# A change to a kernel

A Trainium2 kernel in Tile. Each change is traced through the code before it is run; then its result is given, and at the end why.

## The inputs

From the reference program:

~~~python
D_MODEL = 1024
BATCH = 1
SEQ = 512
DEPTH = 2
CHUNK = 64
N_MEM = 256
D_MIX = D_MODEL
D_A = D_MIX // 2
D_B = D_MIX - D_A
HGRN_KDIM = 128
HGRN_HEADS = D_A // HGRN_KDIM
HGRN_VDIM = D_A // HGRN_HEADS
POOL_WINDOWS = (2, 4, 8, 16)
POOL_GROUPS = len(POOL_WINDOWS)
POOL_CH = D_B // POOL_GROUPS
D_IN = 4 * D_A + D_B
D_FF = ((8 * D_MODEL // 3) + 127) // 128 * 128
XA_HEADS = 4
XA_HEAD_DIM = D_MODEL // XA_HEADS
EPS = 1e-6
kernel_name = 'hymba_hgrn2_pool_macaron_memxattn'
_drawn_inputs = setup_inputs
def setup_inputs(seed: int = 0) -> dict:
    key = jax.random.key(seed)
    ks = jax.random.split(key, 24)
    f32 = jnp.float32
    def nrm(k, shape, scale):
        return jax.random.normal(k, shape, f32) * scale
    def gain(k, shape):
        return 1.0 + 0.1 * jax.random.normal(k, shape, f32)
    L, D, F = DEPTH, D_MODEL, D_FF
    return {
        'x': nrm(ks[0], (BATCH, SEQ, D), 1.0),
        'mem': nrm(ks[1], (BATCH, N_MEM, D), 1.0),
        'ffn1_norm': gain(ks[2], (L, D)),
        'ffn1_w1': nrm(ks[3], (L, D, F), D ** -0.5),
        'ffn1_w3': nrm(ks[4], (L, D, F), D ** -0.5),
        'ffn1_w2': nrm(ks[5], (L, F, D), F ** -0.5),
        'mix_norm': gain(ks[6], (L, D)),
        'w_in': nrm(ks[7], (L, D, D_IN), D ** -0.5),
        'lb_logits': nrm(ks[8], (L, D_A), 1.0),
        'hgrn_norm': gain(ks[9], (L, D_A)),
        'pool_w': nrm(ks[10], (L, POOL_GROUPS, POOL_CH, POOL_CH), POOL_CH ** -0.5),
        'pool_scale': gain(ks[11], (L, D_B)),
        'w_out': nrm(ks[12], (L, D_MIX, D), D_MIX ** -0.5),
        'xa_norm': gain(ks[13], (L, D)),
        'mem_norm': gain(ks[14], (L, D)),
        'xa_wq': nrm(ks[15], (L, D, D), D ** -0.5),
        'xa_wkv': nrm(ks[16], (L, D, 2 * D), D ** -0.5),
        'xa_wo': nrm(ks[17], (L, D, D), D ** -0.5),
        'ffn2_norm': gain(ks[18], (L, D)),
        'ffn2_w1': nrm(ks[19], (L, D, F), D ** -0.5),
        'ffn2_w3': nrm(ks[20], (L, D, F), D ** -0.5),
        'ffn2_w2': nrm(ks[21], (L, F, D), F ** -0.5),
        'final_norm': gain(ks[22], (D,)),
    }
def setup_inputs(seed=0):
    import zlib
    import numpy as np
    out = dict(_drawn_inputs(seed))
    spreads = {}
    factors = {'xa_norm': 4.622, 'mem_norm': 3.164}
    for name, (base, spread) in spreads.items():
        noise = np.random.default_rng([zlib.crc32(name.encode()), seed]).standard_normal(out[name].shape)
        drawn = base * np.exp(spread * noise) if base else spread * noise
        out[name] = __import__('jax').numpy.asarray(drawn.astype(out[name].dtype))
    for name, factor in factors.items():
        out[name] = (out[name] * factor).astype(out[name].dtype)
    return out
~~~

## The kernel

This version passes the check below. Parts that the changes do not touch are left out, as marked.

~~~python
from contextlib import ExitStack
import concourse.bass as bass
import concourse.tile as tile
from concourse import mybir
from concourse._compat import with_exitstack
F32 = mybir.dt.float32
F32R = mybir.dt.float32r
I32 = mybir.dt.int32
AF = mybir.ActivationFunctionType
ALU = mybir.AluOpType
AX = mybir.AxisListType
P = 128
D = 1024
T = 512
M = 256
L = 2
NK = D // P
NT = T // P
DA = 512
H = 4
FF = 2816
NJ = FF // P
EPS = 1e-6
# ... lines 24 to 31 left out
VROW = {}
# ... lines 33 to 37 left out
def trunk_kernel(ctx: ExitStack, tc: tile.TileContext, ap: dict, out: bass.AP):
    nc = tc.nc
    pe, act, dve, pool = nc.tensor, nc.scalar, nc.vector, nc.gpsimd
    const = ctx.enter_context(tc.tile_pool(name="const", bufs=1))
    sp = ctx.enter_context(tc.tile_pool(name="sp", bufs=SLOTS))
    tp = ctx.enter_context(tc.tile_pool(name="tp", bufs=2))
    sm = ctx.enter_context(tc.tile_pool(name="sm", bufs=3))
    pacc = ctx.enter_context(tc.tile_pool(name="pacc", bufs=4, space=bass.MemoryType.PSUM))
    pp = ctx.enter_context(tc.tile_pool(name="pp", bufs=4, space=bass.MemoryType.PSUM))
    def acc_tile():
        return pacc.tile([P, 512], F32, tag="acc", name="acc")
    def ps_tile():
        return pp.tile([P, 512], F32, tag="ps", name="ps")
# ... lines 51 to 55 left out
    def split(hi, lo, src, scale=None):
# ... lines 57 to 62 left out
    def mm3(o, a, b, start, stop, more=False):
        pe.matmul(o, a[0], b[0], start=start, stop=False, skip_group_check=more)
        pe.matmul(o, a[0], b[1], start=False, stop=False, skip_group_check=more)
        pe.matmul(o, a[1], b[0], start=False, stop=stop, skip_group_check=more)
    class Weights:
        SPLIT, LOAD = 5, 7
# ... lines 69 to 80 left out
        def ahead(self, i, n):
# ... lines 82 to 86 left out
        def load(self, i):
            if i in self.raw or i in self.hl:
                return
            if len(self.src[i]) == 2:
                c1, c2 = self.src[i]
                s1, t1 = s_tile([P, NK, P], F32, "wsum"), s_tile([P, NK, P], F32, "raw")
# ... lines 93 to 100 left out
            src, a, b = self.src[i]
            t = s_tile([P, 1024], F32, "raw")
            tv = t[:, :a * b].rearrange("p (a b) -> p a b", b=b)
            nc.sync.dma_start(tv, src)
            self.raw[i] = t
        def cut(self, i):
# ... lines 107 to 110 left out
            if len(self.src[i]) == 2:
# ... lines 112 to 117 left out
                yield
                h1, l1 = pair()
                split(h1, l1, s1)
                yield
                s2 = s_tile([P, 1024], F32, "wsum")
                dve.tensor_tensor(s2[:, :512], s1[:, 512:], a11, op=ALU.add)
                dve.tensor_tensor(s2[:, 512:], s2[:, :512], a12, op=ALU.add)
                yield
                h2, l2 = pair()
                split(h2, l2, s2)
                yield
# ... lines 129 to 133 left out
                yield
                return
            _, a, b = self.src[i]
            hi, lo = s_tile([P, 1024], F32R, "whi"), s_tile([P, 1024], F32R, "wlo")
            n = a * b
            split(hi[:, :n], lo[:, :n], raw[:, :n])
            self.hl[i] = tuple(t[:, :n].rearrange("p (a b) -> p a b", b=b) for t in (hi, lo))
            yield
        def step(self):
            while self.todo:
                if next(self.todo[0], self) is self:
                    self.todo.pop(0)
                else:
                    return
        def half(self, i, c, what):
            src, a, b = self.src[i]
            if i not in self.raw:
                self.raw[i] = s_tile([P, 1024], F32, "raw")
                self.hl[i] = tuple(s_tile([P, NK, P], F32R, x) for x in ("whi", "wlo"))
            t = self.raw[i].rearrange("p (a b) -> p a b", b=b)[:, 4 * c:4 * c + 4]
            if what == "load":
                nc.sync.dma_start(t, src[:, 4 * c:4 * c + 4])
            else:
                hi, lo = self.hl[i]
                split(hi[:, 4 * c:4 * c + 4], lo[:, 4 * c:4 * c + 4], t)
                if c:
                    self.raw.pop(i)
        def next(self):
            i = self.at
            self.at += 1
            while self.todo:
                self.step()
            block = len(self.src[i]) == 2
            near = any(len(x) == 2 for x in self.src[i:i + 4])
            ahead = [*self.ahead(i, 4 if near else self.SPLIT)]
            if i + 3 == len(self.src) - 1:
                ahead.append(i + 3)
            for j in ahead:
                if j not in self.hl:
                    self.todo.append(self.cut(j))
                    if not block or j == i:
                        while self.todo:
                            self.step()
            for j in self.ahead(i, self.LOAD):
                self.load(j)
            return self.hl.pop(i)
    def groups(nk, order=None):
# ... lines 181 to 186 stand in the diff
        for w1, w3, w2 in (("ffn1_w1", "ffn1_w3", "ffn1_w2"), ("ffn2_w1", "ffn2_w3", "ffn2_w2")):
            for lo, hi in PARTS:
                for j in range(lo, hi):
                    if j < PLAIN[2 * l + (w1 == "ffn2_w1")]:
                        wts.cols(ap[w1][l], j)
                        wts.cols(ap[w3][l], j)
                    elif j % 2 == 0:
                        wts.block(ap[w1][l], j)
                        wts.block(ap[w3][l], j)
                if hi == NJ and w1 == "ffn2_w1" and l == L - 1:
                    for k in [*range(lo, hi)] * 2:
                        wts.rows(ap[w2][l], k, 1, 0, D)
                else:
                    wts.project(ap[w2][l][lo * P:hi * P, :], hi - lo)
            if w1 == "ffn1_w1":
                for c in (4, 5, 6, 7, 0, 1, 2, 3, 12, 13, 14, 15):
                    wts.cols(ap["w_in"][l], c)
                for k in range(0, NK, 2):
                    wts.rows(ap["w_in_v"][l], k, 2, 0, DA)
                for g in POOL_ORDER:
                    wts.cols(ap["w_in"][l], 16 + g)
                wts.project(ap["w_out"][l], NK, MIX_OUT)
                for c in range(NK):
                    wts.cols(ap["xa_wk"][l], c)
                for c in range(NK):
                    wts.cols(ap["xa_wq"][l], c)
                for k in range(NK):
                    wts.rows(ap["xa_wv"][l], k, 1, 0, D)
                wts.project(ap["xa_wo"][l], NK)
    xall = const.tile([P, NK, T], F32, name="xall")
    xT = [xall[:, d] for d in range(NK)]
    vec = const.tile([P, NV], F32, name="vec")
    nc.scalar.dma_start(vec, ap["vec"])
    for c, ce, half in ((0, 1, 0), (1, 2, None), (2, 4, 1), (4, 6, None), (6, 8, None)):
        nc.sync.dma_start(xall[:, c:ce], ap["x"][:, c:ce])
        if half is not None:
            wts.half(0, half, "load")
            wts.half(1, half, "load")
    fixed = const.tile([P, P + 16 + 64 * len(MASKS)], F32, name="fixed")
    nc.sync.dma_start(fixed, ap["fixed"])
    ident = fixed[:, :P]
# ... lines 228 to 234 left out
    act.copy(ones_r, ones)
    nhalf = const.tile([P, 4], F32, name="nhalf")
    pool.memset(nhalf, -0.5)
# ... lines 238 to 240 left out
    lbt = const.tile([P, L, H], F32, name="lbt")
    olb = const.tile([P, L, H], F32, name="olb")
    def lower_bounds():
        at = VROW["lb_logits"]
        lg = [vec[:, at + l * H:at + (l + 1) * H] for l in range(L)]
        lmx = sm.tile([P, H], F32, tag="lmx", name="lmx", bufs=1)
        le = sm.tile([P, L, H], F32, tag="le", name="le", bufs=1)
        lsum = sm.tile([P, H], F32, tag="lsum", name="lsum", bufs=1)
# ... lines 249 to 252 left out
        dve.tensor_tensor(lsum, le[:, 0], le[:, 1], op=ALU.add)
# ... lines 254 to 257 left out
        dve.tensor_tensor(lsum, le[:, 0], le[:, 1], op=ALU.add)
        dve.tensor_tensor(lbt[:, 1], lsum, le[:, 0], op=ALU.subtract)
        dve.tensor_scalar(olb, lbt, -1.0, 1.0, op0=ALU.mult, op1=ALU.add)
    memr = const.tile([P, M], F32, name="memr")
    def prepare_mem():
        mr = [s_tile([P, D], F32, "mraw") for _ in range(2)]
        for i in range(2):
            nc.sync.dma_start(mr[i], ap["mem"][i * P:(i + 1) * P, :])
        yield
        mss = sm.tile([P, 2], F32, tag="mss", name="mss", bufs=1)
# ... lines 268 to 276 left out
    def col_rsqrt(sq, inv, tag, tile=acc_tile):
        ps = tile()
# ... lines 279 to 282 left out
        col = sm.tile([P, NT], F32, tag=tag, name=tag)
        pool.tensor_tensor(col, v, nhalf, op=ALU.pow)
        return col
    def diagonals(col, n=NT):
# ... lines 287 to 300 left out
    class Norm:
        def __init__(self, gain, l, row=True, late=2, rest=2, far=4):
# ... lines 303 to 309 left out
        def add(self, d):
            self.part(d)
            self.square(d)
        def part(self, d):
            hi, lo = h_pair()
# ... lines 315 to 320 left out
                s = tp.tile([P, T], F32, tag="sq", name="sq", bufs=4)
# ... lines 322 to 331 left out
        def tick(self):
            self.ticks += 1
            if self.ticks == self.late:
                self.col = col_rsqrt(self.sq, 1.0 / D, "rcol")
                if self.row:
                    self.dg = diagonals(self.col)
            if self.ticks == self.late + self.rest and self.row:
                pr = col_to_row(self.dg)
                self.r = tp.tile([P, T], F32, tag="rrow", name="rrow", bufs=1)
                act.copy(self.r, pr)
                for fn in self.waiting:
                    fn()
# ... lines 344 to 348 left out
    def project(nk, parts, f, after, order=None, tiles=(ps_tile, acc_tile), between=()):
        gs = groups(nk, order)
        between = list(between)
        late = []
        for half in range(2):
            accs = [tiles[half]() for _ in range(4)]
            for gi, g in enumerate(gs):
                whl = wts.next()
                n = len(g)
                last = gi == len(gs) - 1
# ... lines 359 to 377 left out
    def col_matmul(ps, parts, n=T, tick=None):
        whl = wts.next()
        for k in range(NK):
            mm3(ps[:, :n], (whl[0][:, k, :], whl[1][:, k, :]), parts[k], start=k == 0, stop=k == NK - 1)
            if tick and k % 2:
                tick()
    HT = T // 2
    class Pairs:
# ... lines 386 to 390 left out
        def operands(self):
# ... lines 392 to 399 left out
            def cut(f, ts):
                hi, lo = self.b[f]
# ... lines 402 to 406 left out
            def sums(fn, a, b):
                t = s_tile([P, 4, HT], F32, "bsum")
                for i in range(2):
                    fn(t[:, 2 * i:2 * i + 2], a[i], b[i])
                return t
# ... lines 412 to 423 left out
            t1 = sums(less, b11, b12)
# ... lines 425 to 439 left out
            t3 = sums(less, b22, b12)
# ... lines 441 to 446 left out
        def product(self, ps, a, b, start):
            a, b = self.w[a], self.b[b]
            for k in range(4):
                mm3(ps[:, :HT], (a[0][:, k], a[1][:, k]), (b[0][:, k], b[1][:, k]), start=start and k == 0, stop=k == 3,
                    more=not start)
# ... lines 452 to 494 left out
    class Gate:
        def __init__(self):
            self.t = [tp.tile([P, T], F32, tag="gate", name="gate", bufs=4) for _ in range(2)]
        def add(self, i, half, ps, t):
            o = self.t[i][:, half * HT:(half + 1) * HT]
            dve.tensor_tensor(o, ps[:, :HT], t, op=ALU.add)
            if half:
                o = self.t[0] if i == 0 else o
                act.activation(o, o, AF.Silu, scale=-1.0 if i else 1.0)
        def done(self, ps):
            act.activation(self.t[1][:, :HT], ps[:, :HT], AF.Silu, scale=-1.0)
    class Up:
# ... lines 507 to 509 left out
            self.t = [tp.tile([P, T], F32, tag="up", name="up", bufs=3) for _ in range(2)]
        def add(self, i, half, ps, t):
            o = self.t[i][:, half * HT:(half + 1) * HT]
            dve.tensor_tensor(o, ps[:, :HT], t, op=ALU.add)
            if i:
                dve.scalar_tensor_tensor(o, o, -1.0, self.gate.t[1][:, HT:], op0=ALU.mult, op1=ALU.mult)
            elif half:
                dve.tensor_tensor(self.t[0], self.t[0], self.gate.t[0], op=ALU.mult)
                split(self.a[0][0], self.a[0][1], self.t[0])
# ... lines 519 to 521 left out
    def ffn(norm, plain, after, start=None, between=None):
# ... lines 523 to 532 left out
        for lo, hi in PARTS:
            a = []
            for j in range(lo, hi):
                if j >= plain:
                    ahl = s_tile([P, 2, T], F32R, "ahl")
                    a.append((ahl[:, 0], ahl[:, 1]))
                    if j % 2:
                        gate = Gate()
# ... lines 541 to 550 left out
                t1 = tp.tile([P, T], F32, tag="gate", name="t1", bufs=4)
# ... lines 552 to 556 left out
                if p3 is None:
                    p3 = ps_tile()
                    col_matmul(p3, norm.h, tick=norm.tick)
                t3 = tp.tile([P, T], F32, tag="up", name="t3", bufs=3)
                ahl = s_tile([P, 2, T], F32R, "ahl")
                def right(p3=p3, t1=t1, t3=t3, ahl=ahl):
                    dve.tensor_tensor(t3, p3, norm.r, op=ALU.mult)
                    pool.tensor_tensor(t3, t1, t3, op=ALU.mult)
                    split(ahl[:, 0], ahl[:, 1], t3)
# ... lines 566 to 568 left out
            for _ in operands:
                pass
            pairs.close()
            if hi == NJ and after is None:
                return a
            project(hi - lo, a, 0.5, after if hi == NJ else (lambda d: None), tiles=(acc_tile, ps_tile),
                    between=[lambda: next(between, None)] * 8 if between and hi == NJ else ())
    def mix(l, norm, mem, after):
        f = [s_tile([P, 2, T], F32, "f") for _ in range(2)]
        kg = [s_tile([P, 2, T], F32, "kg") for _ in range(2)]
        q = [s_tile([P, 2, T], F32, "q") for _ in range(2)]
        qf = [s_tile([P, 2, T], F32, "qf") for _ in range(2)]
        atd = [s_tile([P, 2, NT, P], F32, "atd") for _ in range(2)]
        pw = s_tile([P, 4, P], F32, "pw")
        nc.sync.dma_start(pw, ap["pool_w"][l])
        for h in range(H):
            ps = ps_tile()
            col_matmul(ps, norm.h, tick=norm.tick)
            def forget(h=h, ps=ps):
                z = tp.tile([P, T], F32, tag="gate", name="z", bufs=4)
                sn = tp.tile([P, T], F32, tag="up", name="sn", bufs=3)
                dve.tensor_tensor(z, ps, norm.r, op=ALU.mult)
                act.activation(sn, z, AF.Sigmoid, scale=-1.0)
                act.activation(z, z, AF.Sigmoid)
                dve.tensor_scalar(f[h // 2][:, h % 2], z, olb[:, l, h:h + 1], lbt[:, l, h:h + 1], op0=ALU.mult, op1=ALU.add)
                dve.tensor_scalar(kg[h // 2][:, h % 2], sn, olb[:, l, h:h + 1], None, op0=ALU.mult)
            norm.then(forget)
        r = norm.r
        for h in range(H):
            ps = ps_tile()
            col_matmul(ps, norm.h)
            dve.tensor_tensor(q[h // 2][:, h % 2], ps, r, op=ALU.mult)
            pool.tensor_tensor(qf[h // 2][:, h % 2], q[h // 2][:, h % 2], f[h // 2][:, h % 2], op=ALU.mult)
        last = []
        def products(a, b):
            t = tp.tile([P, T], F32, tag="sq", name="qk", bufs=4)
            hl = s_tile([P, 2, T], F32R, "qkp")
            pool.tensor_tensor(t if len(a.shape) == 2 else t.rearrange("p (h n) -> p h n", h=2), a, b, op=ALU.mult)
            split(hl[:, 0], hl[:, 1], t)
            return hl
# ... lines 609 to 611 left out
        def place(g, m, rows):
            o = atd[g].rearrange("p h i (b e j) -> p (h i) b e j", e=2, j=m)[:, :, :, 1, :]
            src = rows.rearrange("p (x b j) -> p x b j", x=2 * NT, j=m)
            mk = masks[m].rearrange("p (o b j) -> p o b j", o=1, j=m).broadcast_to([P, 2 * NT, 64 // m, m])
            dve.copy_predicated(o, mk, src)
        keys = [None, None]
        def first_halves(g, m):
            keys[g] = tp.tile([P, T], F32, tag="sq", name="keys", bufs=4)
            src = kg[g].rearrange("p h (b e j) -> p h b e j", e=2, j=m)[:, :, :, 0, :]
            if m > 4:
                act.copy(keys[g].rearrange("p (h b j) -> p h b j", h=2, j=m), src)
                return
            for hh in range(2):
                dst = keys[g][:, hh * HT:(hh + 1) * HT].rearrange("p (i j b) -> p i b j", i=NT, j=m)
                act.copy(dst, src[:, hh].rearrange("p (i b) j -> p i b j", i=NT))
        spreads = [s_tile([P, 2, T], F32, "spread") for _ in range(2)]
        for t in spreads:
            pool.memset(t, 0.0)
        spread = {m: spreads[i % 2] for i, m in enumerate((2, 4, 8, 16))}
        packed = [None]
        def dense(g, m):
            ps = ps_tile()
            for hh in range(2):
                for i in range(NT):
                    c = hh * HT + i * 64
                    b = qf[g][:, hh, i * P:(i + 1) * P].rearrange("p (b e j) -> p b e j", e=2, j=m)[:, :, 1, :]
                    pe.matmul(ps[0:64, c:c + 64], keys[g][:, c:c + 64], b, start=True, stop=True)
            if m == 32:
# ... lines 640 to 646 stand in the diff
            act.copy(packed[0][:, g], ps[0:64])
            if g == 1:
                n = max(m, 64 // m)
                for x in range(64 // n):
                    rows = slice(x, P, 2 * m) if m <= 4 else slice(2 * m * x, 2 * m * x + m)
                    nc.scalar.dma_start(spread[m][rows], packed[0][x * n:(x + 1) * n])
        def levels():
            tot = f
            odd = [qf[g].rearrange("p h (n e) -> p h n e", e=2)[:, :, :, 1] for g in range(2)]
            even = [kg[g].rearrange("p h (n e) -> p h n e", e=2)[:, :, :, 0] for g in range(2)]
            near = [[products(q[g][:, hh], kg[g][:, hh]) for hh in range(2)] + [products(odd[g], even[g])] for g in range(2)]
            yield
# ... lines 659 to 664 stand in the diff
                            ps = ps_tile()
                            column_sums(ps, near[g][hh])
                            dve.tensor_tensor(atd[g][:, hh], ps.rearrange("p (i t) -> p i t", t=P),
                                              ident.rearrange("p (o t) -> p o t", o=1).broadcast_to([P, NT, P]), op=ALU.mult)
                            yield
# ... lines 670 to 686 stand in the diff
                    tx = tot[g].rearrange("p h (b e) -> p (h b) e", e=2)
                    dve.tensor_tensor(kv[:, :, 0, :], kv[:, :, 0, :], tx[:, :, 1:2].broadcast_to([P, 2 * nb, m]), op=ALU.mult)
                    dve.tensor_tensor(qv[:, :, 1, :], qv[:, :, 1, :], tx[:, :, 0:1].broadcast_to([P, 2 * nb, m]), op=ALU.mult)
                    nt_ = s_tile([P, 2, nb], F32, "tot") if m == 1 else sm.tile([P, 2, nb], F32, tag=f"tot{m}", name="tot", bufs=2)
                    dve.tensor_tensor(nt_, tv[:, :, :, 0], tv[:, :, :, 1], op=ALU.mult)
# ... lines 692 to 748 stand in the diff
            wh, wl = wts.next()
            for e in range(2):
                k = 2 * k2 + e
                for i in range(NT):
# ... lines 753 to 759 stand in the diff
        pts = {}
# ... lines 761 to 767 stand in the diff
            dve.tensor_tensor(u[:, 16:], ps, r, op=ALU.mult)
            src, dst, w_ = u, sa, 1
            while w_ < win:
                pool.tensor_tensor(dst[:, 16:], src[:, 16:], src[:, 16 - w_:16 + T - w_], op=ALU.add)
                src, dst = dst, (sb if dst is sa else sa)
                w_ *= 2
            pt = tp.tile([P, T], F32, tag="gate" if g % 2 else "up", name="pt", bufs=4 if g % 2 else 3)
            dve.scalar_tensor_tensor(pt, src[:, 16:], 1.0 / win, u[:, 16:], op0=ALU.mult, op1=ALU.subtract)
# ... lines 776 to 782 stand in the diff
            hi, lo = h_pair()
            split(hi, lo, ps, scale=vcol("pool_scale", l, g))
            parts[4 + g] = (hi, lo)
        o = [None] * H
        def read(h):
            g, hh = h // 2, h % 2
            ps = ps_tile()
            for i in range(NT):
                sl = slice(i * P, (i + 1) * P)
                pe.matmul(ps[:, sl], atd[g][:, hh, i], v[i // 2][:, i % 2, h * P:(h + 1) * P], start=True, stop=i == 0)
                if i:
                    pe.matmul(ps[:, sl], qf[g][:, hh, sl], st[g][:, hh, i - 1], start=False, stop=True)
            sq = tp.tile([P, T], F32, tag="sq", name="osq", bufs=4)
            act.activation(sq, ps, AF.Square)
            ss = sm.tile([P, NT], F32, tag="oss", name="oss")
            dve.reduce_sum(ss, sq.rearrange("p (i d) -> p i d", d=P), axis=AX.X)
            dve.tensor_scalar(ss, ss, 1.0 / P, EPS, op0=ALU.mult, op1=ALU.add)
            col = sm.tile([P, NT], F32, tag="ocol", name="ocol")
            pool.tensor_tensor(col, ss, nhalf, op=ALU.pow)
            o[h] = tp.tile([P, T], F32, tag="gate" if h % 2 else "up", name="o", bufs=4 if h % 2 else 3)
            dve.tensor_tensor(o[h].rearrange("p (i d) -> p i d", d=P), ps.rearrange("p (i d) -> p i d", d=P),
                              col.rearrange("p (i o) -> p i o", o=1).broadcast_to([P, NT, P]), op=ALU.mult)
        def emit(h):
            ps = ps_tile()
            for i in range(NT):
                pe.transpose(ps[:, i * P:(i + 1) * P], o[h][:, i * P:(i + 1) * P], ident)
            t = tp.tile([P, T], F32, tag="sq", name="og", bufs=4)
            dve.scalar_tensor_tensor(t, ps, vcol("hgrn_norm", l, h), sg[h // 2][:, h % 2], op0=ALU.mult, op1=ALU.mult)
# ... lines 811 to 817 stand in the diff
        for k2 in range(NK // 2):
            mt = s_tile([P, 2, M], F32, "mt")
            nc.sync.dma_start(mt, ap["memT"][:, 2 * k2:2 * k2 + 2])
            yield
            dve.tensor_tensor(mt, mt, memr.rearrange("p (o m) -> p o m", o=1).broadcast_to([P, 2, M]), op=ALU.mult)
            t = s_tile([P, 2, 2, M], F32R, "mn")
            for e in range(2):
                k = 2 * k2 + e
                split(t[:, 0, e], t[:, 1, e], mt[:, e], scale=vcol("mem_norm", l, k))
                mn.append((t[:, 0, e], t[:, 1, e]))
            yield
    def xattn(l, norm, mn, after):
        kT = []
        for c in range(NK):
            ps = ps_tile()
            col_matmul(ps, mn, n=M)
            if c % 2 == 0:
                t = s_tile([P, 2, 2, M], F32R, "kT")
            split(t[:, 0, c % 2], t[:, 1, c % 2], ps[:, :M])
            kT.append((t[:, 0, c % 2], t[:, 1, c % 2]))
            if c % 3 == 2:
                norm.tick()
        qT = []
        for c in range(NK):
            ps = ps_tile()
            col_matmul(ps, norm.h)
            t = s_tile([P, 2, T], F32R, "qT")
            split(t[:, 0], t[:, 1], ps)
            qT.append((t[:, 0], t[:, 1]))
        sr = sm.tile([P, NT], F32, tag="sr", name="sr", bufs=2)
        dve.tensor_scalar(sr, norm.col, XSCALE, None, op0=ALU.mult)
        pr = []
        for i in range(NT):
            sl = slice(i * P, (i + 1) * P)
            pi = s_tile([P, XH, M], F32, "p")
            mx = sm.tile([P, XH], F32, tag="mx", name="mx")
            su = sm.tile([P, XH], F32, tag="su", name="su")
            for hp_ in range(2):
                ps = ps_tile()
                for hh in range(2):
                    h = 2 * hp_ + hh
                    for c in range(2):
                        x = qT[2 * h + c]
                        mm3(ps[:, hh * M:(hh + 1) * M], (x[0][:, sl], x[1][:, sl]), kT[2 * h + c], start=c == 0, stop=c == 1)
# ... lines 862 to 864 left out
                for hh in range(2):
                    h = 2 * hp_ + hh
                    act.activation(pi[:, h], ps[:, hh * M:(hh + 1) * M], AF.Exp, bias=mx[:, h:h + 1], scale=sr[:, i:i + 1],
                                   accum_out=su[:, h:h + 1])
# ... lines 869 to 872 left out
        v = [(s_tile([P, D], F32R, "vh"), s_tile([P, D], F32R, "vl")) for _ in range(2)]
        accs = [acc_tile() for _ in range(4)]
        for k in range(NK):
            wh, wl = wts.next()
            last = k == NK - 1
            for hf in range(2):
                cs = slice(hf * 512, (hf + 1) * 512)
                for i in range(2):
                    sl = slice(i * P, (i + 1) * P)
                    mm3(accs[2 * hf + i], (mn[k][0][:, sl], mn[k][1][:, sl]), (wh[:, 0, cs], wl[:, 0, cs]),
                        start=k == 0, stop=last)
                    if last:
                        split(v[i][0][:, cs], v[i][1][:, cs], accs[2 * hf + i])
        parts = []
        pT = {}
        def turn(h):
            pT[h] = []
            for mc in range(2):
                ps = ps_tile()
                for i in range(NT):
                    pe.transpose(ps[:, i * P:(i + 1) * P], pr[i][:, h, mc * P:(mc + 1) * P], ident)
                t = s_tile([P, 2, T], F32R, "pT")
                split(t[:, 0], t[:, 1], ps)
                pT[h].append((t[:, 0], t[:, 1]))
        def read(h):
            for dc in range(2):
                ps = acc_tile()
                cs = slice(h * 256 + dc * P, h * 256 + (dc + 1) * P)
                for mc in range(2):
                    mm3(ps, (v[mc][0][:, cs], v[mc][1][:, cs]), pT[h][mc], start=mc == 0, stop=mc == 1)
                hi, lo = h_pair()
                split(hi, lo, ps)
                parts.append((hi, lo))
        turn(0), turn(1), read(0), turn(2), read(1), turn(3), read(2), read(3)
        project(NK, parts, 1.0, after)
    def finish(a):
        n = len(a)
# ... lines 910 to 971 stand in the diff
        if d < 4:
            wts.half(d % 2, d // 2, "split")
# ... lines 974 to 990 stand in the diff
        mem = prepare_mem()
        next(mem)
        yield
        yield
        lower_bounds()
        yield
        yield from mem
    for l in range(L):
        nxt = Norm("mix_norm", l)
        if l == 0:
            ffn(norm, PLAIN[0], nxt.add, start=begin, between=early())
        else:
            ffn(norm, PLAIN[2], nxt.add)
        norm, nxt = nxt, Norm("xa_norm", l, row=False)
        mn = []
        mem = memory(l, mn)
        mix(l, norm, mem, nxt.add)
        for _ in mem:
            pass
        norm, nxt = nxt, Norm("ffn2_norm", l)
        xattn(l, norm, mn, nxt.add)
        norm = nxt
        if l + 1 < L:
            nxt = Norm("ffn1_norm", l + 1)
            ffn(norm, PLAIN[1], nxt.add)
            norm = nxt
        else:
            finish(ffn(norm, PLAIN[3], None))
def _layout(inputs):
    import numpy as np
    a = {n: np.asarray(v) for n, v in inputs.items()}
    def cols(w):
        return w.reshape(L, NK, P, -1, P).transpose(0, 3, 2, 1, 4)
    def parts(x):
        return x.T.reshape(NK, P, -1).transpose(1, 0, 2)
# ... lines 1026 to 1030 left out
    o["final_norm"] = a["final_norm"].reshape(1, D)
# ... lines 1032 to 1034 left out
    o["xa_wk"] = cols(a["xa_wkv"][:, :, :D])
    o["xa_wv"] = a["xa_wkv"][:, :, D:]
# ... lines 1037 to 1040 left out
def kernel(**inputs):
    import concourse.bacc as _bacc
    import concourse.tile as _tile
    from concourse.bass_utils import run_bass_kernel_spmd as _run
# ... lines 1045 to 1049 left out
    out = nc.dram_tensor("out_0_dram", (1, T, D), F32, kind="ExternalOutput").ap()
# ... lines 1051 to 1054 left out
~~~

## The check

Each version is built for the chip and then run in the instruction-level simulator with its race detector on. The run must end, and the outputs must be finite and agree with the reference within bounds. A version can fail by a data race, a semaphore race, a deadlock, NaN or inf, wrong values, a read of memory that it has not written, or a refusal by the build. The simulator fills memory that was never written with NaN and refuses most reads of bytes that still belong to an earlier tile. Tile gives a tile its slot at its first write; tiles of one tag take their slots in the order in which the code first writes them, while other ready work may be reordered; a deadlock over slots is found when the kernel is built.

## Change 1, to the kernel above

~~~diff
--- before.py
+++ after.py
@@ -181,6 +181,7 @@
         order = list(order or range(nk))
         return [order[i:i + 2] for i in range(0, nk, 2)]
     wts = Weights()
+    STEPS = (3, 4, 7, 8, 11, 12, 15, 22, 28, 34, 40, 45)
     MIX_OUT = [6, 7, 4, 5, 0, 1, 2, 3]
     POOL_ORDER = [3, 2, 1, 0]
     for l in range(L):
@@ -640,7 +641,7 @@
                 for b in range(2):
                     src = ps[b * 32:b * 32 + 32].rearrange("p (h i t) -> p h i t", h=2, i=NT)[:, :, :, b * 32:b * 32 + 32]
                     for hh in range(2):
-                        dve.tensor_copy(atd[g][b * 64:b * 64 + 32, hh, :, b * 64 + 32:b * 64 + 64], src[:, hh])
+                        act.copy(atd[g][b * 64:b * 64 + 32, hh, :, b * 64 + 32:b * 64 + 64], src[:, hh])
                 return
             if g == 0:
                 packed[0] = s_tile([64, 2, T], F32, "packed")
@@ -659,6 +660,19 @@
             for m in (1, 2, 4, 8, 16, 32, 64):
                 nb = T // (2 * m)
                 tots = [None, None]
+                if 1 < m <= 32:
+                    for g in range(2):
+                        dense(g, m)
+                elif m > 32:
+                    for g in range(2):
+                        ps = ps_tile()
+                        for hh in range(2):
+                            for i in range(NT):
+                                a = kg[g][:, hh, i * P:i * P + 64]
+                                b = qf[g][:, hh, i * P + 64:(i + 1) * P]
+                                pe.matmul(ps[0:64, (hh * NT + i) * 64:(hh * NT + i + 1) * 64], a, b, start=True, stop=True)
+                        act.copy(atd[g][0:64, :, :, 64:128].rearrange("p h i t -> p (h i) t"),
+                                 ps[0:64, :].rearrange("p (x t) -> p x t", t=64))
                 for g in range(2):
                     if m == 1:
                         for hh in range(2):
@@ -670,17 +684,6 @@
                         ps = ps_tile()
                         column_sums(ps, near[g][2])
                         place(g, m, ps)
-                    elif m <= 32:
-                        dense(g, m)
-                    else:
-                        ps = ps_tile()
-                        for hh in range(2):
-                            for i in range(NT):
-                                a = kg[g][:, hh, i * P:i * P + 64]
-                                b = qf[g][:, hh, i * P + 64:(i + 1) * P]
-                                pe.matmul(ps[0:64, (hh * NT + i) * 64:(hh * NT + i + 1) * 64], a, b, start=True, stop=True)
-                        dve.tensor_copy(atd[g][0:64, :, :, 64:128].rearrange("p h i t -> p (h i) t"),
-                                        ps[0:64, :].rearrange("p (x t) -> p x t", t=64))
                     tv = tot[g].rearrange("p h (b e) -> p h b e", e=2)
                     kv = kg[g].rearrange("p h (b e j) -> p (h b) e j", e=2, j=m)
                     qv = qf[g].rearrange("p h (b e j) -> p (h b) e j", e=2, j=m)
@@ -692,57 +695,49 @@
                     tots[g] = nt_
                     if m < 32:
                         first_halves(g, 2 * m)
-                    if g == 1 and 2 < m <= 32:
-                        for x in range(2):
-                            place(x, m // 2, spread[m // 2][:, x])
+                    if m == 1:
+                        yield
+                if 2 < m <= 32:
+                    for g in range(2):
+                        place(g, m // 2, spread[m // 2][:, g])
+                if m > 1:
                     yield
                 tot = tots
             last.extend(tot)
         st = [s_tile([P, 2, NT - 1, P], F32, "st") for _ in range(2)]
-        def states():
-            kt = {}
-            def turn(h):
-                ps = ps_tile()
-                for i in range(NT - 1):
-                    pe.transpose(ps[:, i * P:(i + 1) * P], kg[h // 2][:, h % 2, i * P:(i + 1) * P], ident)
-                kt[h] = tp.tile([P, T], F32, tag="sq", name="kt", bufs=4)
-                act.copy(kt[h][:, :(NT - 1) * P], ps[:, :(NT - 1) * P])
-            def carry(h):
-                g, hh = h // 2, h % 2
-                ps = ps_tile()
-                for i in range(NT - 1):
-                    sl = slice(i * P, (i + 1) * P)
-                    pe.matmul(ps[:, sl], kt[h][:, sl], v[i // 2][:, i % 2, h * P:(h + 1) * P], start=True, stop=True)
-                s = st[g][:, hh]
-                act.copy(s[:, 0], ps[:, :P])
-                for i in range(1, NT - 1):
-                    dve.scalar_tensor_tensor(s[:, i], s[:, i - 1], last[g][:, hh, i:i + 1], ps[:, i * P:(i + 1) * P],
-                                             op0=ALU.mult, op1=ALU.add)
-            for h in range(H):
-                turn(h)
-                yield
-                if h:
-                    carry(h - 1)
-                    yield
-            carry(H - 1)
-        def recurrent():
-            yield from levels()
-            yield from states()
-        lev = recurrent()
-        def step(n=1):
-            for _ in range(n):
-                next(lev, None)
-        step()
+        kt = {}
+        def turn(h):
+            ps = ps_tile()
+            for i in range(NT - 1):
+                pe.transpose(ps[:, i * P:(i + 1) * P], kg[h // 2][:, h % 2, i * P:(i + 1) * P], ident)
+            kt[h] = tp.tile([P, T], F32, tag="sq", name="kt", bufs=4)
+            act.copy(kt[h][:, :(NT - 1) * P], ps[:, :(NT - 1) * P])
+        def carry(h):
+            g, hh = h // 2, h % 2
+            ps = ps_tile()
+            for i in range(NT - 1):
+                sl = slice(i * P, (i + 1) * P)
+                pe.matmul(ps[:, sl], kt[h][:, sl], v[i // 2][:, i % 2, h * P:(h + 1) * P], start=True, stop=True)
+            s = st[g][:, hh]
+            act.copy(s[:, 0], ps[:, :P])
+            for i in range(1, NT - 1):
+                dve.scalar_tensor_tensor(s[:, i], s[:, i - 1], last[g][:, hh, i:i + 1], ps[:, i * P:(i + 1) * P],
+                                         op0=ALU.mult, op1=ALU.add)
+        lev = levels()
+        at = 0
+        def tick():
+            nonlocal at
+            at += 1
+            if at in STEPS:
+                next(lev)
+        next(lev)
         sg = [s_tile([P, 2, T], F32, "sg") for _ in range(2)]
         for h in range(H):
             ps = ps_tile()
-            col_matmul(ps, norm.h)
-            t1 = tp.tile([P, T], F32, tag="gate", name="gz", bufs=4)
-            t3 = tp.tile([P, T], F32, tag="up", name="gs", bufs=3)
+            col_matmul(ps, norm.h, tick=tick)
+            t1 = sg[h // 2][:, h % 2]
             dve.tensor_tensor(t1, ps, r, op=ALU.mult)
-            act.activation(t3, t1, AF.Sigmoid)
-            pool.tensor_tensor(sg[h // 2][:, h % 2], t1, t3, op=ALU.mult)
-            step(2)
+            act.activation(t1, t1, AF.Silu)
         v = [s_tile([P, 2, DA], F32, "v") for _ in range(2)]
         accs = [acc_tile() for _ in range(NT)]
         for k2 in range(NK // 2):
@@ -753,7 +748,7 @@
                     sl = slice(i * P, (i + 1) * P)
                     mm3(accs[i], (norm.h[k][0][:, sl], norm.h[k][1][:, sl]), (wh[:, e], wl[:, e]),
                         start=k == 0, stop=k == NK - 1)
-            step(1)
+                tick(), tick()
         for i in range(NT):
             dve.tensor_scalar(v[i // 2][:, i % 2], accs[i], norm.col[:, i:i + 1], None, op0=ALU.mult)
         parts = [None] * NK
@@ -761,7 +756,7 @@
         for g in POOL_ORDER:
             win = 2 ** (g + 1)
             ps = ps_tile()
-            col_matmul(ps, norm.h)
+            col_matmul(ps, norm.h, tick=tick)
             u, sa, sb = (s_tile([P, 16 + T], F32, x) for x in ("u", "sa", "sb"))
             for t in (u, sa, sb):
                 pool.memset(t[:, :16], 0.0)
@@ -776,7 +771,7 @@
             dve.tensor_tensor(pt[:, :win], src[:, 16:16 + win], cnt[:, :win], op=ALU.mult)
             dve.tensor_tensor(pt[:, :win], pt[:, :win], u[:, 16:16 + win], op=ALU.subtract)
             pts[g] = pt
-            step(2)
+        assert next(lev, None) is None
         def pooled(g):
             ps = ps_tile()
             pe.matmul(ps, pw[:, g], pts[g], start=True, stop=True)
@@ -811,7 +806,8 @@
             hi, lo = h_pair()
             split(hi, lo, t)
             parts[h] = (hi, lo)
-        step(2), pooled(3), step(), pooled(2), step(), pooled(1), step(), read(0), pooled(0), step(2), read(1), read(2), emit(0), read(3), emit(1)
+        pooled(3), turn(0), pooled(2), carry(0), turn(1), pooled(1), carry(1), turn(2), turn(3), pooled(0)
+        carry(2), read(0), carry(3), read(1), read(2), emit(0), read(3), emit(1)
         project(NK, parts, 1.0, after, order=MIX_OUT, tiles=(acc_tile, acc_tile),
                 between=[lambda: emit(2), lambda: emit(3), *[lambda: next(mem, None)] * 8])
     def memory(l, mn):
@@ -910,62 +906,79 @@
         gain = s_tile([P, D], F32, "gain")
         nc.scalar.dma_start(gain, ap["final_norm"].broadcast_to([P, D]))
         y = [s_tile([P, D], F32, "y") for _ in range(NT)]
-        ss = sm.tile([P, NT, 2], F32, tag="fss", name="fss", bufs=1)
+        ss = sm.tile([P, NT, 3], F32, tag="fss", name="fss", bufs=1)
         def turn(i):
             for hf in range(2):
                 ps = ps_tile()
                 for c in range(4):
                     pe.transpose(ps[:, c * P:(c + 1) * P], xT[hf * 4 + c][:, i * P:(i + 1) * P], ident)
                 act.copy(y[i][:, hf * 512:(hf + 1) * 512], ps)
+        def add(i, at, ps, lo, hi):
+            yi = y[i][:, lo:hi]
+            dve.scalar_tensor_tensor(yi, ps, 0.5, yi, op0=ALU.mult, op1=ALU.add)
+            sq = tp.tile([P, 512], F32, tag="sq", name="fsq", bufs=4)
+            act.activation(sq[:, :hi - lo], yi, AF.Square, accum_out=ss[:, i, at:at + 1])
+        def sums(i):
+            v = sm.tile([P, 1], F32, tag="fv", name="fv", bufs=4)
+            dve.tensor_tensor(v, ss[:, i, 0:1], ss[:, i, 1:2], op=ALU.add)
+            dve.tensor_scalar(v, v, 1.0 / D, EPS, op0=ALU.mult, op1=ALU.add)
+            return v
+        def scale(i, v, ahead=False):
+            y0, y1, sl = y[i][:, :512], y[i][:, 512:], slice(i * P, (i + 1) * P)
+            col = sm.tile([P, 1], F32, tag="fcol", name="fcol", bufs=4)
+            pool.tensor_tensor(col, v, nhalf[:, 0:1], op=ALU.pow)
+            if ahead:
+                act.activation(y0, y0, AF.Copy, scale=col)
+            else:
+                dve.scalar_tensor_tensor(y0, y0, col, gain[:, :512], op0=ALU.mult, op1=ALU.mult)
+            nc.scalar.dma_start(out[0, sl, :512], y0)
+            dve.scalar_tensor_tensor(y1, y1, col, gain[:, 512:], op0=ALU.mult, op1=ALU.mult)
+            nc.sync.dma_start(out[0, sl, 512:], y1)
         tiles = (acc_tile, ps_tile)
+        w = {}
+        def products(ps, i, js, lo, hi):
+            sl = slice(i * P, (i + 1) * P)
+            for j in js:
+                mm3(ps, (a[j][0][:, sl], a[j][1][:, sl]), (w[j][0][:, 0, lo:hi], w[j][1][:, 0, lo:hi]), start=j == 0, stop=j == n - 1)
         for half in range(2):
             mine = (2 * half, 2 * half + 1)
             accs = {(i, hf): tiles[half]() for i in mine for hf in range(2)}
-            w = {}
-            tail = [[n - 4, n - 3, n - 2, n - 1]] if half else [[j] for j in range(n - 4, n)]
-            for js in [[j] for j in range(n - 4)] + tail:
-                for j in js:
-                    w[j] = wts.next()
-                if not half and js[0] < NT:
-                    turn(js[0])
+            for j in range(n - 4 if half else n):
+                w[j] = wts.next()
+                if not half and j < 2:
+                    turn(j)
                 for i in mine:
-                    sl = slice(i * P, (i + 1) * P)
-                    final = half and i == mine[1]
                     for hf in range(2):
-                        cs = slice(hf * 512, (hf + 1) * 512)
-                        for j in js:
-                            mm3(accs[i, hf], (a[j][0][:, sl], a[j][1][:, sl]), (w[j][0][:, 0, cs], w[j][1][:, 0, cs]),
-                                start=j == 0, stop=j == n - 1)
-                        if js[-1] < n - 1:
-                            continue
-                        yi = y[i][:, cs]
-                        dve.scalar_tensor_tensor(yi, accs[i, hf], 0.5, yi, op0=ALU.mult, op1=ALU.add)
-                        sq = tp.tile([P, 512], F32, tag="sq", name="fsq", bufs=4)
-                        act.activation(sq, yi, AF.Square, accum_out=ss[:, i, hf:hf + 1])
-                        if not final:
-                            pool.tensor_tensor(yi, yi, gain[:, cs], op=ALU.mult)
-                    if js[-1] < n - 1:
-                        continue
-                    y0, y1 = y[i][:, :512], y[i][:, 512:]
-                    if final:
-                        dve.tensor_tensor(y0, y0, gain[:, :512], op=ALU.mult)
-                    v = sm.tile([P, 1], F32, tag="fv", name="fv")
-                    dve.tensor_tensor(v, ss[:, i, 0:1], ss[:, i, 1:2], op=ALU.add)
-                    dve.tensor_scalar(v, v, 1.0 / D, EPS, op0=ALU.mult, op1=ALU.add)
-                    col = sm.tile([P, 1], F32, tag="fcol", name="fcol")
-                    pool.tensor_tensor(col, v, nhalf[:, 0:1], op=ALU.pow)
-                    act.activation(y0, y0, AF.Copy, scale=col)
-                    nc.scalar.dma_start(out[0, sl, :512], y0)
-                    if final:
-                        dve.scalar_tensor_tensor(y1, y1, col, gain[:, 512:], op0=ALU.mult, op1=ALU.mult)
-                    else:
-                        dve.tensor_scalar(y1, y1, col, None, op0=ALU.mult)
-                    nc.sync.dma_start(out[0, sl, 512:], y1)
+                        products(accs[i, hf], i, [j], hf * 512, (hf + 1) * 512)
+                        if j == n - 1:
+                            add(i, hf, accs[i, hf], hf * 512, (hf + 1) * 512)
+                if half and j < 2:
+                    turn(2 + j)
+        i, k = 2, 3
+        js = range(n - 4, n)
+        for j in js:
+            w[j] = wts.next()
+        for hf in range(2):
+            products(accs[i, hf], i, js, hf * 512, (hf + 1) * 512)
+            add(i, hf, accs[i, hf], hf * 512, (hf + 1) * 512)
+            scale(hf, sums(hf))
+        products(accs[k, 0], k, js, 0, 512)
+        add(k, 0, accs[k, 0], 0, 512)
+        dve.tensor_tensor(y[k][:, :512], y[k][:, :512], gain[:, :512], op=ALU.mult)
+        scale(i, sums(i))
+        for q in range(2):
+            lo = 512 + 256 * q
+            products(accs[k, 1][:, 256 * q:256 * q + 256], k, js, lo, lo + 256)
+            add(k, 1 + q, accs[k, 1][:, 256 * q:256 * q + 256], lo, lo + 256)
+            if q == 0:
+                v = sums(k)
+        dve.tensor_scalar(v, ss[:, k, 2:3], 1.0 / D, v, op0=ALU.mult, op1=ALU.add)
+        scale(k, v, ahead=True)
     idle = ps_tile()
     def rest(n):
         for _ in range(n):
             pe.matmul(idle[:, :P], ones, ones, start=True, stop=True)
-    rest(13)
+    rest(11)
     norm = Norm("ffn1_norm", 0, late=1, rest=0, far=0)
     for d in range(NK):
         norm.part(d)
@@ -974,17 +987,13 @@
     def begin(norm):
         ps = [ps_tile(), ps_tile(), acc_tile(), acc_tile()]
         w = {}
-        for p, k2 in ((0, 0), (1, 0), (0, 1), (1, 1), (0, 2), (1, 2), (0, 3), (1, 3),
-                      (2, 0), (2, 1), (2, 2), (2, 3), (3, 0), (3, 1), (3, 2), (3, 3)):
+        for p, k in [(p, k) for k in range(NK) for p in range(2)] + [(p, k) for p in (2, 3) for k in range(NK)]:
             if p not in w:
                 w[p] = wts.next()
-            for k in (2 * k2, 2 * k2 + 1):
-                mm3(ps[p], (w[p][0][:, k], w[p][1][:, k]), norm.h[k], start=k == 0, stop=k == NK - 1)
-            if p < 2 and k2 < 3:
-                rest(2)
-            while norm.n < NK and p + k2 > 3:
+            mm3(ps[p], (w[p][0][:, k], w[p][1][:, k]), norm.h[k], start=k == 0, stop=k == NK - 1)
+            while norm.n < NK and p + k > 7:
                 norm.square(norm.n)
-            if p == 2 and k2 == 2:
+            if p == 2 and k == 5:
                 norm.tick()
         return ps
     def early():
~~~

### Trace

1. The diff, hunk by hunk.
 - `STEPS`: a tuple of 12 tick numbers.
 - `dense`, m == 32: the PSUM to `atd` copy moves from `dve.tensor_copy` to `act.copy`.
 - `levels`: both groups' dense products move ahead of the `g` loop (tag "ps"); `place` moves after it; the m = 64 copy moves to ScalarE; the yields change.
 - `states`/`recurrent`/`step` become `turn`, `carry`, `tick`, with "kt" in tag "sq", bufs 4.
 - Silu gate: computed in place in `sg`, leaving tags "gate" and "up".
 - v loop and pool loop: ticks replace steps; an `assert` ends `levels`.
 - Tail of `mix`: a new order of `pooled`, `turn`, `carry`, `read`.
 - `finish`: `ss` grows to [P, NT, 3]; new helpers; `turn(2)` and `turn(3)` move into half 1; the last accumulator is finished in two 256-column pieces.
 - `rest(13)` becomes `rest(11)`; `begin` interleaves per k.

2. Does `levels` run to its end? Its yields are 1 after `near`; for m = 1, per group, 2 in the `hh` loop and 1 at the end, so 6; for m = 2..64 one each, so 6. Total 13. The bare `next(lev)` takes the first and `STEPS` takes 12. Ticks: `col_matmul` ticks at k = 1, 3, 5, 7, so the gate loop gives 16; the v loop gives 4 × 2 × 2 = 16; the pool loop gives 16. Total 48, past 45. The final `next(lev, None)` resumes after yield 13 and runs `last.extend(tot)`. It closes there, before `carry` reads `last[g]`.

3. Can `levels` inside an open `col_matmul` exhaust tag "ps" (bufs=4)? The first gate trip holds one accumulator and takes steps at ticks 3 and 4, one `column_sums` tile each. The fourth trip, at tick 15, takes two `dense` tiles; a pool trip, for instance tick 45, takes two for m = 64. At most three are involved, and each `levels` tile is freed by its own `act.copy`, multiply or `place`, none of which needs the open accumulator. Closed.

4. Do the hoisted products read the right data? For m = 2, `dense(0, 2)` and `dense(1, 2)` read `keys[g]` from `first_halves(g, 2)` at m = 1 and `qf[g]` as scaled by the m = 1 pass. `dense(0, m)` reads only group 0, and the group 1 scaling of the same m still comes after `dense(1, m)`. At m = 64 `kg[g]` and `qf[g]` were last scaled at m = 32. `place` for m // 2 reads `spread[m // 2]`, filled by DMAs from the previous pass. At m = 4, `dense` packs level 4 into `spreads[1]`, while level 2 lies in `spreads[0]`; at m = 8 the DMAs into `spreads[0]` come after level 2's place at m = 4. Closed.

5. Is `act.copy` legal at the changed places? It reads PSUM and writes fp32 SBUF, which the Trainium skill's PSUM page allows ScalarE. The starts are partitions 0 and 32 in, 0 and 64 out, the same ranges as before, with partitions in dim 0. No fault is found here.

6. Gate: `t1 = sg[h // 2][:, h % 2]` is written by `dve.tensor_tensor` before `act.activation(t1, t1, AF.Silu)`. z·sigmoid(z) is Silu, so the value is unchanged, and `emit` reads it afterwards.

7. Tail order in `mix`: `turn(0)` precedes `carry(0)`, `turn(1)` precedes `carry(1)`, and both `turn(2)` and `turn(3)` precede `carry(2)`. `read(0)` follows `carry(0)`, `read(2)` follows `carry(2)`, and `read(3)` follows `carry(3)`. In tag "sq" the greatest overlap is kt[2], kt[3] and one "osq", within 4. In "up", pt[2] and pt[0] are consumed by `pooled` before o[0] is written; "gate" is alike. Closed.

8. `begin`: the pairs run k = 0..7 for p = 0 and 1, then p = 2, then 3. `start=k == 0` opens each group in its own tile. The tick sits at (2, 5), and `norm.square` is driven from p + k > 7, first at (1, 7). All eight squares are issued there, before the tick. Each `norm.h[k]` exists from `norm.part(d)`. Closed.

9. `finish`, arithmetic. `ss[:, i, 0]` and `[1]` are filled by `add`; `[2]` only for row block 3, and only read there. For k = 3, `v = sums(k)` covers columns 0:768, then `ss[:, k, 2:3]`/D is added. For `ahead=True`, y[3]'s first half already has gain. For the rest, `scale` applies both factors. The values agree.

10. `finish`, half 0. `accs` come from `acc_tile` (tag "acc", bufs=4), all four held. `turn(0)` and `turn(1)` use `ps_tile()` from the other pool, whose four slots are not held by these sums. No conflict.

11. `finish`, half 1. `tiles[1]` is `ps_tile`, so `accs` holds (2,0), (2,1), (3,0), (3,1) in tag "ps", which has `bufs=4`. At j = 0 the loop `for i in mine: for hf in range(2): products(...)` first-writes all four, so all four slots are taken. Next comes `if half and j < 2: turn(2 + j)`, and `turn(2)` does `ps = ps_tile()` followed by `pe.transpose(ps[...])`. That is a fifth tile of the tag. Which of the four can be freed for it?

12. Take accs[2, 0]. Its last reader is `add(2, 0, ...)`, which runs `dve.scalar_tensor_tensor(yi, ps, 0.5, yi, ...)` and so reads y[2][:, :512]. Those bytes are written by `act.copy(y[i][:, hf * 512:...], ps)` inside `turn(2)`, from the very tile that has no slot. accs[2, 1] needs y[2][:, 512:] from the second tile of `turn(2)`. accs[3, 0] and accs[3, 1] need y[3] from `turn(3)`, whose "ps" tiles come later still in the tag's order.

13. Can reordering break the cycle? Tiles of a tag are first written in code order, so the four sums take slots before the transposes' tile. Letting the later matmuls run ahead completes the sums, but the adds still need y. The free slots of `pacc` do not help, since `turn` asks for `ps_tile()`. The removed code did all four turns in half 0 (`if not half and js[0] < NT`), where the sums lived in `acc`; that separation is gone. The cycle is: slot → add → y[2] → transpose → slot. It does not depend on timing.

14. Remaining place: `accs[k, 1]` starts as a 512-column group and ends as two 256-column pieces, each with its own stop, without `skip_group_check`. The written bits were set for all 512 columns at j = 0, so both pieces add correctly in hardware terms. The Trainium skill says `last_mm` has no effect on the chip. How the group check treats the second piece is not shown, and nothing is rested on it. The read of piece 0 and the writes of piece 1 share a bank of one tile, which Tile orders.

15. Weighing: the level schedule, the moved copies, the carries and the norm arithmetic close. The half 1 turns in `finish` demand a fifth "ps" slot while all four holders wait on those turns' output. That is certain on every schedule and is met when slots are assigned during the build, ahead of any simulated value. The forecast is a deadlock over PSUM slots, found by the build.

Verdict before the run: it deadlocks (chance of passing: 3 in 100).

### Result

The version deadlocked.

~~~text
DeadlockException: Deadlock detected!
Tile ps_19180 (needed by I-19181, InstMatmult from kernel.py::914) is waiting for a slot of tag 'ps' (without tag= or offset=, a tile's tag is its name) of pool 'pp' (bufs=4); all of that tag's slots are held by ps_19160, ps_19161, ps_19162, ps_19163.
If the tiles on a line above must be live at the same time, raise bufs= for their tag or give some of them another tag.
  line 1060, in kernel: with _tile.TileContext(nc, schedule_with_timeline_sim=True) as tc:
~~~

## Why change 1 failed

Another version passed the same check. Against the failing version:

~~~diff
--- before.py
+++ after.py
@@ -907,9 +907,9 @@
         nc.scalar.dma_start(gain, ap["final_norm"].broadcast_to([P, D]))
         y = [s_tile([P, D], F32, "y") for _ in range(NT)]
         ss = sm.tile([P, NT, 3], F32, tag="fss", name="fss", bufs=1)
-        def turn(i):
+        def turn(i, tile):
             for hf in range(2):
-                ps = ps_tile()
+                ps = tile()
                 for c in range(4):
                     pe.transpose(ps[:, c * P:(c + 1) * P], xT[hf * 4 + c][:, i * P:(i + 1) * P], ident)
                 act.copy(y[i][:, hf * 512:(hf + 1) * 512], ps)
@@ -936,24 +936,25 @@
             nc.sync.dma_start(out[0, sl, 512:], y1)
         tiles = (acc_tile, ps_tile)
         w = {}
-        def products(ps, i, js, lo, hi):
+        def products(ps, i, js, lo, hi, more=False):
             sl = slice(i * P, (i + 1) * P)
             for j in js:
-                mm3(ps, (a[j][0][:, sl], a[j][1][:, sl]), (w[j][0][:, 0, lo:hi], w[j][1][:, 0, lo:hi]), start=j == 0, stop=j == n - 1)
+                mm3(ps, (a[j][0][:, sl], a[j][1][:, sl]), (w[j][0][:, 0, lo:hi], w[j][1][:, 0, lo:hi]), start=j == 0, stop=j == n - 1,
+                    more=more)
         for half in range(2):
             mine = (2 * half, 2 * half + 1)
             accs = {(i, hf): tiles[half]() for i in mine for hf in range(2)}
             for j in range(n - 4 if half else n):
                 w[j] = wts.next()
                 if not half and j < 2:
-                    turn(j)
+                    turn(j, ps_tile)
                 for i in mine:
                     for hf in range(2):
                         products(accs[i, hf], i, [j], hf * 512, (hf + 1) * 512)
                         if j == n - 1:
                             add(i, hf, accs[i, hf], hf * 512, (hf + 1) * 512)
                 if half and j < 2:
-                    turn(2 + j)
+                    turn(2 + j, acc_tile)
         i, k = 2, 3
         js = range(n - 4, n)
         for j in js:
@@ -968,7 +969,7 @@
         scale(i, sums(i))
         for q in range(2):
             lo = 512 + 256 * q
-            products(accs[k, 1][:, 256 * q:256 * q + 256], k, js, lo, lo + 256)
+            products(accs[k, 1][:, 256 * q:256 * q + 256], k, js, lo, lo + 256, more=q > 0)
             add(k, 1 + q, accs[k, 1][:, 256 * q:256 * q + 256], lo, lo + 256)
             if q == 0:
                 v = sums(k)
~~~

In half 1 of `finish`, `tiles[half]` is `ps_tile`, so the four `accs` are tiles of tag 'ps', which has bufs=4. The j = 0 `products` calls write all four, and they take ps_19160 to ps_19163. Then `turn(2 + j)` calls `ps = ps_tile()`, and its `pe.transpose` needs a fifth slot, ps_19180.

No holder can let go. Each is last read by `add`, whose `dve.scalar_tensor_tensor(yi, ps, 0.5, yi, ...)` also reads y[2] or y[3]. `act.copy` writes those bytes only from the transposes' own tiles. The code and the message give four slots for tag 'ps', and here a slot returns only after its tile's last access, the read in `add`.

Before the change, `if not half and js[0] < NT` ran all four turns in half 0, where the sums were 'acc' tiles.

The repair cures it: `turn(i, tile)` takes its pool as an argument and half 1 passes `acc_tile`. Half 0's four 'acc' sums are released by their `add` calls, which need only y[0] and y[1], produced through `ps_tile`. The `more=q > 0` edit does not touch this cycle.

On a chip. The build stops while the instructions are being ordered, so no program exists and nothing reaches a chip.

The trace in hindsight. The forecast was right, for the right cause. Steps 11 to 13 decided it, and the message lists the same four holders and a transpose waiting.

Step 7 is false in "the greatest overlap is kt[2], kt[3] and one "osq"": `carry(2)` precedes `read(0)`, so in code order at most two such tiles are live.

Step 8's "All eight squares are issued there" rests on left-out lines that set `norm.n`. Step 14's doubt about the group check stays open: this build stopped earlier, and the passing version sets `more` for the second piece; the form without it is not run.

To carry over. When work that takes tiles is moved to another loop phase, recount that phase's holders of the same tag, and check whether their last readers need the output of the moved work.
